# A change to a kernel

A Trainium2 kernel in raw Bass. Each change is traced through the code before it is run; then its result is given, and at the end why.

## The inputs

From the reference program:

~~~python
D_MODEL = 1024
BATCH = 1
SEQ = 512
DEPTH = 2
CHUNK = 64
Q_BLOCK = 128
N_MIXERS = 2
EPS = 1e-6
A_HEADS = 8
A_LAT = 128
IDX_HEADS = 8
IDX_DIM = 64
TOPK_MAX = 256
A_Q_COLS = A_HEADS * A_LAT
A_IN_COLS = A_Q_COLS + A_LAT + IDX_HEADS * IDX_DIM + IDX_DIM + IDX_HEADS
B_HEADS = D_MODEL // 256
B_DK = D_MODEL // B_HEADS
B_DV = 2 * B_DK
B_IN_COLS = 2 * D_MODEL + 2 * (B_HEADS * B_DV)
ROPE_BASE = 10000.0
D_FF = 2816
CONV_W = 3
N_A = (DEPTH + N_MIXERS - 1) // N_MIXERS
N_B = DEPTH // N_MIXERS
DEPTH_2 = 1
SG_WIDTH = 512
SG_GROUPS = 8
SG_GROUP_DIM = SG_WIDTH // SG_GROUPS
CHUNK_2 = 128
CV_WIDTH = 512
CV_KERNEL = 31
SB_HEADS = 8
SB_HEAD_DIM = 64
SB_WIDTH = SB_HEADS * SB_HEAD_DIM
N_BRANCH = 3
FFN_KERNEL = 3
IN_COLS = 2 * SG_WIDTH + 2 * CV_WIDTH + 3 * SB_WIDTH + N_BRANCH * D_MODEL
_drawn_inputs = setup_inputs
def setup_inputs(seed=0):
    out = dict(first_inputs(seed))
    for name, value in second_inputs(seed + 1).items():
        if name != "x":
            out[name + "_2"] = value
    return out
def setup_inputs(seed=0):
    import zlib
    import numpy as np
    out = dict(_drawn_inputs(seed))
    spreads = {}
    factors = {'a_q_g': 8.0,
     'a_k_g': 8.0,
     'b_out_g': 5.248,
     'f_conv_b': 4.351,
     'b_gate_2': 3.345,
     'sg_ln_g_2': 19.452,
     'sg_ln_b_2': 19.006,
     'cv_ln_g_2': 11.814,
     'cv_ln_b_2': 15.373,
     'q_norm_g_2': 61.638,
     'k_norm_g_2': 69.303,
     'sg_b_2': 6.705,
     'ln2_g_2': 5.458,
     'ffn_conv_b_2': 5.713}
    for name, (base, spread) in spreads.items():
        noise = np.random.default_rng([zlib.crc32(name.encode()), seed]).standard_normal(out[name].shape)
        drawn = base * np.exp(spread * noise) if base else spread * noise
        out[name] = __import__('jax').numpy.asarray(drawn.astype(out[name].dtype))
    for name, factor in factors.items():
        out[name] = (out[name] * factor).astype(out[name].dtype)
    return out
~~~

## The kernel

This version passes the check below. Parts that the changes do not touch are left out, as marked.

~~~python
from contextlib import ExitStack
import numpy as np
from itertools import chain
import concourse.bass as bass
from concourse import mybir
F = mybir.dt.float32
R = mybir.dt.float32r
I = mybir.dt.int32
ALU = mybir.AluOpType
ACT = mybir.ActivationFunctionType
AX = mybir.AxisListType
T = 512
# ... lines 13 to 21 left out
def weight_units():
    u = {}
    K8 = range(8)
    for j in range(4):
        u["aiq", j] = [("a_w_in", 0, k, 1152 + 128 * j, 128) for k in K8]
    u["aik",] = [("a_w_in", 0, k, 1664, 72) for k in K8]
    u["ac",] = [("a_w_in", 0, k, 1024, 128) for k in K8]
# ... lines 29 to 67 left out
    for key, blocks in weight_units().items():
# ... lines 69 to 72 left out
PARAMS = [("nm0", 8), ("nf0", 8), ("nm1", 8), ("nf1", 8), ("ln1", 8), ("ln2", 8), ("aq", 1), ("ak", 1),
          ("aiq", 1), ("aik", 1), ("bog", 16), ("cvw", 124), ("cvb", 4), ("cvg", 4), ("cvlb", 4),
# ... lines 75 to 111 left out
IQ_STATS = ["iq0", "iq1", "iq2", "iq3", "ik"]
class Plan:
    def __init__(self, mem, dram, counted=None, sems=None):
# ... lines 115 to 119 left out
        self.index = counted.index if counted else {}
# ... lines 121 to 126 left out
    def sig(self, name, key=None, by=1):
        n = self.count[name] = self.count.get(name, 0) + by
        self.value[name, key] = n
        return (self.sems[name] if self.sems else None), by
    def at(self, name, key=None):
        return (self.sems[name], self.known[name, key]) if self.sems else (None, 1)
    def take(self, ring, n, key):
        i = self.uses[ring] = self.uses.get(ring, -1) + 1
        self.user[ring, i] = key
        self.slot[ring, key] = i % n
        return i % n, self.user.get((ring, i - n))
    def freed(self, ring, key):
        return self.at(*self.end[ring, key]) if self.sems else (None, 1)
    def slot_of(self, ring, key):
        return self.slot.get((ring, key), 0)
# ... lines 142 to 154 left out
    def cut(self, name, a, n=T):
# ... lines 156 to 160 left out
    def hs(self):
        return [(self.H(k, 0), self.H(k, 1)) for k in range(8)]
# ... lines 163 to 172 left out
    def small(self, name, w):
        if name == "kst":
            return [self.m["SM"][:, 440 + k * 4:444 + k * 4] for k in range(3)]
        if name in IQ_STATS:
            base = 16 + 8 * IQ_STATS.index(name)
# ... lines 178 to 180 left out
        base = STATS.index(name) % 2 * 192
# ... lines 182 to 184 left out
    def ahead(self, key, early=False):
        return self.index[key] + 1 + (RING if early else LEAD)
def bank(P, e, key, hold=False):
    b = P.free[0] if P.longest_free else min(P.free, key=lambda x: (x - P.turn) % 8)
    P.free.remove(b)
    P.turn = b + 1
    prev = P.user.get(("ps", b))
# ... lines 192 to 214 left out
def hi_to(P, e, n):
    while P.hi_n < min(n, len(P.order)):
        i = P.hi_n
        P.hi_n += 1
        hi, lo, raw = w_parts(P, i)
        e.wait_ge(*P.at(f"w_in{i % STAGE}", i))
        if i >= RING:
            e.wait_ge(*P.at(*P.unit_end[i - RING]))
        e.activation(hi, raw, ACT.Copy).then_inc(*P.sig("w_hi", i))
# ... lines 224 to 230 left out
def unit(P, e, key, end):
    if key not in P.index:
        P.index[key] = len(P.order)
        P.order.append(key)
    if key not in P.begun:
        P.begun.add(key)
        e.wait_ge(*P.at("w_lo", P.index[key]))
    i = P.index[key]
    P.unit_end[i] = end
# ... lines 240 to 242 left out
def upper_unit(P, e, key, end):
    if key not in P.index:
        P.index[key] = len(P.order)
        P.order.append(key)
    i = P.index[key]
    e.wait_ge(*P.at("w_hi", i))
    P.unit_end[i] = end
# ... lines 250 to 256 left out
def feature(P, e, key, rows, of=None, off=0, ready=None, hold=False):
# ... lines 258 to 266 left out
    for u, key in enumerate(units):
# ... lines 268 to 282 left out
def stat_mm(P, e, name, n, row, src, ready, half=False, first=False):
# ... lines 284 to 300 left out
    for n, part in enumerate(rows):
        t = e.matmul(b, halves[:, 64 * row:64 * row + 128], part, start=n == 0, stop=n == 1)
    t.then_inc(*P.sig("spread", (name, row)))
def spread_mm(P, e, name, r, row, hold=False):
    b = bank(P, e, (name, "spread", row), hold)
    y = P.small(name, 4 * r)[1]
    e.wait_ge(*P.at("rstd", name))
    for j in range(4):
        l = y[:, j * r + row:j * r + row + 1].to_broadcast([128, 128])
        t = e.matmul(b[:, j * 128:(j + 1) * 128], l, P.con(C_ID), start=True, stop=True)
    t.then_inc(*P.sig("spread", (name, row)))
# ... lines 312 to 319 left out
def dve_rstd(P, e, name, r, n, last, norm=None):
# ... lines 321 to 349 left out
    e.activation(P.H(k, 0), P.X(k), ACT.Identity, scale=P.par(ph, k)).then_inc(*P.sig("h_hi", (ph, k)))
# ... lines 351 to 375 left out
def pe_sum(P, e, ph):
    bank(P, e, (ph, "sum"))
    stat_mm(P, e, ph, 1, 0, P.m["ACC"][:, :], ("acc", (ph, 7)), first=True)
def dve_norm(P, e, ph):
    dve_rstd(P, e, ph, 1, 1024, 0)
    a, y, _ = P.small(ph, 4)
# ... lines 382 to 391 left out
def pe_ffn(P, e, L, ph):
    def up(g):
        for p in range(*FFN_GROUPS[g]):
            for m in (p, FT + p):
                feature(P, e, ("up", L, m), P.hs(), ready=(lambda k: [("h_lo", (ph, k))]) if m == 0 else None)
                if m == 0:
                    pe_sum(P, e, ph)
                if m == 1:
                    spread_mm(P, e, ph, 1, 0)
# ... lines 401 to 411 left out
def act_ffn(P, e, L, ph, after, g_end, sc_end):
    fp = P.m["FP"]
    def up(g):
        for p in range(*FFN_GROUPS[g]):
            s = 2 * (p % 2)
            for m, slot in ((p, s), (FT + p, s + 1)):
                key = ("up", L, m)
                if p == 0 and slot == 0:
                    hi_to(P, e, P.ahead(key))
                    act_root(P, e, ph, 1)
                    hi_to(P, e, P.ahead(("up", L, 1)))
                    act_scale(P, e, ph, P.m["ACC"][:, :])
                    hi_to(P, e, P.ahead(("up", L, 1), True))
# ... lines 425 to 432 left out
                hi_to(P, e, P.ahead(key, True) + (1 if p in (1, 2, 3) else 0))
# ... lines 434 to 441 left out
    def down(g):
        for m in range(8):
            key = ("dn", L, g, m)
            hi_to(P, e, P.ahead(key))
# ... lines 446 to 510 left out
def pe_ret(P, e):
    def qk_part(h, part, z):
        feature(P, e, ("bqk", 8 * part + 2 * h + z), P.hs(),
# ... lines 514 to 517 left out
    for part in range(2):
        for z in range(2):
            qk_part(0, part, z)
            if (part, z) == (0, 0):
                pe_sum(P, e, "nm1")
            if (part, z) == (1, 0):
                spread_mm(P, e, "nm1", 1, 0)
    for h in range(4):
        for _ in tokens(P, e, ("bv", h), [("bv", h, u) for u in range(4)]):
            pass
        for j in range(4):
# ... lines 529 to 537 left out
            feature(P, e, ("bg", 4 * h + j), P.hs())
# ... lines 539 to 552 left out
        def spread():
            for i in range(4):
                drop(P, ("ret", h, i))
            spread_mm(P, e, name, 1, 0, True)
# ... lines 557 to 580 left out
def act_ret(P, e, after, g_end):
    def cast(key):
        hi_to(P, e, P.ahead(key, True))
# ... lines 584 to 595 left out
    for part in range(2):
# ... lines 597 to 680 left out
        key = ("bg", 4 * h + j)
# ... lines 682 to 694 left out
    for part in range(2):
# ... lines 696 to 719 left out
        name = f"r{h}"
        for i in range(1, 4):
            dve_acc(P, e, name, i)
        for i in range(4):
            gated(h, i)
        if h == 3:
            add(2, 1, 0)
        dve_rstd(P, e, name, 1, 512, 0, "nm1")
        if h == 3:
            add(2, 1, 1)
            add(2, 2, 0)
        e.wait_ge(*P.at("spread", (name, 0)))
        def y_low(i):
            key = ("ry", h, i)
            e.wait_ge(*P.at("y_hi", (h, i)))
            e.tensor_tensor(r_y(P, h, i, 1), P.TMP(P.slot_of("TMP", key)), r_y(P, h, i, 0).bitcast(F), ALU.subtract).then_inc(
                *P.sig("y_lo", (h, i)))
            P.end["TMP", key] = ("y_lo", (h, i))
        for i in range(4):
            key = ("ry", h, i)
            t, prev = P.take("TMP", 2, key)
            e.wait_ge(*P.freed("TMP", prev))
            e.wait_ge(*P.at("r_gated", (h, i)))
            e.tensor_tensor(P.TMP(t), r_sil(P, i), P.ps((name, "spread", 0)), ALU.mult).then_inc(*P.sig("y_norm", (h, i)))
            if h == 3 and i in (1, 3):
                add(2, *((2, 1) if i == 1 else (3, 0)))
            if i:
                y_low(i - 1)
        P.end["ps", (name, "spread", 0)] = ("y_norm", (h, 3))
        y_low(3)
        if h == 3:
            add(2, 3, 1)
        if h < 3:
            turned(h + 1, 0)
            turned(h + 1, 1)
        for mp in range(1 if h == 2 else 4):
            for z in range(2):
                m = 2 * mp + z
                add(h, mp, z)
                if h == 3 and m:
                    dve_x(P, e, after, m - 1)
    dve_x(P, e, after, 7)
def pool_ret(P, e):
    lo_to(P, e, P.ahead(("bout", 3, 3), True))
S0 = 2560
D_SCO = {1: S0, 2: S0 + 256, 3: S0 + 640}
D_WRK = {1: S0 + 1152, 2: S0 + 1408, 3: S0 + 1792}
D_GROUPS = [(0, 0, "B"), (2, 0, "A"), (1, 0, "B"), (2, 1, "H"), (1, 1, "B"), (3, 0, "A"), (3, 1, "H"), (0, 1, "B")]
# ... lines 768 to 773 stand in the diff
def d_wi(P):
    return P.GF(2560)[64:72, :]
def d_ac(P):
    return P.sc(S0 + 2304)
def d_q(P, h, lo):
    return P.G(lo * 4096 + h * T)
def d_k(P, lo):
    return P.G(8192 + lo * T)
def d_iq(P, j, lo):
    return P.G(9216 + lo * 2048 + j * T)
def d_ik(P, lo):
    return P.G(13312 + lo * T)
def d_c(P, lo):
    return P.G(14336 + lo * T)
def d_pt(P, k, lo):
    qb, _, place = D_GROUPS[k // 4]
    z = {"A": P.G(9216 + lo * 2048, 2048), "B": P.G(15360 if lo else 13312, 1024),
         "H": P.m["H"][:, lo * 2048:lo * 2048 + 2048]}[place][:, 0:512 * (qb + 1)]
    return z.rearrange("p (k c) -> p k c", k=qb + 1)
def d_whole(k):
    return k // 4 < 5
def d_pt_whole(P, k):
    qb, _, place = D_GROUPS[k // 4]
    z = {"A": P.whole("G", 9216, 2048), "B": P.whole("G", 13312, 1024), "H": P.whole("H", 0, 2048)}[place]
    return z[:, 0:512 * (qb + 1)].rearrange("p (k c) -> p k c", k=qb + 1)
def d_c_whole(P):
    return P.sc(S0 + 2816)
def d_group_before(k):
    g = k // 4
    return max((f for f in range(g) if D_GROUPS[f][2] == D_GROUPS[g][2]), default=None)
def d_ms(P, i):
    return P.sc(i * T)
def d_pb(P, i):
    return P.sc((2 + i) * T) if i < 3 else P.GF(2048)
def d_col(P, i):
    return P.m["SM"][:, 424 + 4 * i:428 + 4 * i]
def d_dg(P, i):
    return P.GF(3072 + 128 * i, 128)
def d_root(P, qb, h):
    y = P.small("ast" if h < 4 else "bst", 16)[1]
    return y[:, 4 * qb + h % 4:4 * qb + h % 4 + 1]
def d_filled(n, first=False):
    at = 0
    for h, cuts in D_FILL:
        if n == (at if first else at + len(cuts)):
            return h
        at += len(cuts) + 1
def d_items(n, *stages):
    for d, part in stages:
        if 0 <= n - d < len(D_ITEMS):
            part(n - d, *D_ITEMS[n - d])
def pe_dsa(P, e):
# ... lines 826 to 828 left out
    def first_features():
        o, q = bank(P, e, ("aik",), True), bank(P, e, ("aiq", 0), True)
        wh, wl = unit(P, e, ("aik",), ("feat", ("aik",)))
        for k, (rh, rl) in enumerate(P.hs()):
            if k == 4:
                qh, ql = upper_unit(P, e, ("aiq", 0), ("feat", ("aiq", 0)))
                for n, (h, l) in enumerate(P.hs()[0:4]):
                    c = slice(128 * n, 128 * n + 128)
                    e.matmul(q, qh[:, c], h, start=n == 0, stop=False)
                    e.matmul(q, qh[:, c], l, start=False, stop=False)
            w = slice(72 * k, 72 * k + 72)
            e.wait_ge(*P.at("h_lo", ("nm0", k)))
            t = mm3(e, o[0:72, :], wh[:, w], wl[:, w], rh, rl, k == 0, k == 7)
        t.then_inc(*P.sig("feat", ("aik",)))
        drop(P, ("aik",))
        unit(P, e, ("aiq", 0), ("feat", ("aiq", 0)))
        for k, (rh, rl) in enumerate(P.hs()):
            c = slice(128 * k, 128 * k + 128)
            if k < 4:
                e.matmul(q, ql[:, c], rh, start=False, stop=False)
            else:
                t = mm3(e, q, qh[:, c], ql[:, c], rh, rl, False, k == 7)
        t.then_inc(*P.sig("feat", ("aiq", 0)))
        drop(P, ("aiq", 0))
    def key_stat():
        b, src = bank(P, e, ("ik", "sum")), P.SQ(P.slot_of("SQ", ("d", ("aik",))))
        e.wait_ge(*P.at("sq", ("d", ("aik",))))
        for j in range(4):
            t = e.matmul(b[:, j:j + 1], src[0:64, j * 128:(j + 1) * 128], P.m["CON"][0:64, C_ONE:C_ONE + 1],
                         start=j == 0, stop=True, skip_group_check=True)
        t.then_inc(*P.sig("stat", ("ik", 0)))
        P.end["SQ", ("d", ("aik",))] = ("stat", ("ik", 0))
    def query_stat(j):
        bank(P, e, (f"iq{j}", "sum"))
        stat(f"iq{j}", 2, 0, ("aiq", j), True, True)
    def index(j):
        if j == 0:
            e.wait_ge(*P.at("ix_lo", 4))
            e.wait_ge(*P.at("ik_copy"))
        e.wait_ge(*P.at("ix_lo", j))
        for qb in (1, 2, 3):
            n, c = 128 * (qb + 1), slice(128 * qb, 128 * qb + 128)
            for z in range(2):
                p = slice(64 * z, 64 * z + 64)
                o = bank(P, e, ("ix", j, z, qb))[:, 0:n]
                mm3(e, o, d_iq(P, j, 0)[p, c], d_iq(P, j, 1)[p, c], d_ik(P, 0)[p, 0:n], d_ik(P, 1)[p, 0:n], True,
                    True).then_inc(*P.sig("ix", (j, z, qb)))
    def weights_turn():
        o = bank(P, e, ("wi",))
        e.wait_ge(*P.at("wi_raw"))
        for j in range(4):
# ... lines 880 to 900 stand in the diff
    half_feature(P, e, ("aq", 0), P.hs(), keys)
    drop(P, ("ik", "spread", 0))
    bank(P, e, ("ast", "sum"), True)
    def first_query():
        stat("ast", 4, 0, ("aq", 0), False, True)
        spread_mm(P, e, "kst", 1, 0)
    half_feature(P, e, ("aq", 1), P.hs(), first_query)
    o = bank(P, e, ("ct",))
    e.wait_ge(*P.at("raw"))
    for j in range(4):
        t = e.transpose(o[:, 128 * j:128 * j + 128], d_ac(P)[:, 128 * j:128 * j + 128], P.con(C_ID))
    t.then_inc(*P.sig("c_turn"))
    half_feature(P, e, ("aq", 2), P.hs(), lambda: stat("ast", 4, 1, ("aq", 1), False, False))
    half_feature(P, e, ("aq", 3), P.hs(), lambda: stat("ast", 4, 2, ("aq", 2), False, False))
    fill = (h for h, cuts in D_FILL for _ in half_steps(P, e, ("aq", h), P.hs(), *cuts))
    def logits(k, qb, h):
        n, c = 128 * (qb + 1), slice(128 * qb, 128 * qb + 128)
        o = bank(P, e, ("lg", k))[:, 0:n]
        if k == 0:
            e.wait_ge(*P.at("k_lo"))
        if qb == (2 if h >= 4 else 0):
            e.wait_ge(*P.at("q_lo", h))
        mm3(e, o, d_q(P, h, 0)[:, c], d_q(P, h, 1)[:, c], d_k(P, 0)[:, 0:n], d_k(P, 1)[:, 0:n], True, True).then_inc(
            *P.sig("logits", k))
    def out_steps(m):
# ... lines 926 to 931 stand in the diff
            t = e.matmul(o[:, c], d_pb(P, k % 4)[:, c], d_dg(P, k % 4), start=True, stop=True)
        t.then_inc(*P.sig("p_turn", k))
    def values(k, qb, h):
        if h % 4 != 3:
            return
        s, c = h // 4, slice(128 * qb, 128 * qb + 128)
        o = bank(P, e, ("vl", qb, s))
        e.wait_ge(*P.at("p_hi" if d_whole(k) else "p_lo", k))
        if k == 3:
            e.wait_ge(*P.at("c_scaled"))
        if k == 23:
            e.wait_ge(*P.at("c_lo"))
        for kt in range(qb + 1):
            cc = slice(128 * kt, 128 * kt + 128)
            if d_whole(k):
                t = e.matmul(o, d_c_whole(P)[:, cc], d_pt_whole(P, k)[:, kt, :], start=kt == 0, stop=kt == qb)
                continue
            r = [d_pt(P, k, z)[:, kt, :] for z in (0, 1)]
            t = mm3(e, o, d_c(P, 0)[:, cc], d_c(P, 1)[:, cc], r[0], r[1], kt == 0, kt == qb)
        t.then_inc(*P.sig("values", k // 4))
    outputs = [(d_q(P, k, 0), d_q(P, k, 1)) for k in range(8)]
    outs = [out_steps(m) for m in range(2)]
    for n in range(D_STEPS):
        if n:
            d_items(n, (0, logits))
        next(fill, None)
        if n == 0:
            stat("ast", 4, 3, ("aq", 3), False, False)
            drop(P, ("ast", "sum"))
            d_items(n, (0, logits))
        h = d_filled(n - 2)
        if h == 4:
            bank(P, e, ("bst", "sum"), True)
        if h:
            stat("bst", 4, h - 4, ("aq", h), False, h == 4)
        if n == 12:
            drop(P, ("bst", "sum"))
        if n == D_STEPS - 4:
            e.wait_ge(*P.at("o_lo", (3, 0)))
            next(outs[0])
        d_items(n, (3, turn), (6, values))
    next(outs[1])
    e.wait_ge(*P.at("o_lo", (0, 1)))
    for out in outs:
        next(out)
    P.longest_free = False
    for m in range(2, 8):
        feature(P, e, ("aout", m), outputs)
def act_dsa(P, e, after):
    def cast(key, early=False):
        hi_to(P, e, P.ahead(key, early))
    def index_query(j):
        u = ("aiq", j)
        e.wait_ge(*P.at("feat", u))
        e.activation(d_iq(P, j, 0), P.ps(u), ACT.Identity, scale=P.par("aiq")).then_inc(*P.sig("ix_hi", j))
        act_square(P, e, ("d", u), P.ps(u), ("feat", u))
    def index(j):
        for qb in (1, 2, 3):
            for z in range(2):
                o = P.ps(("ix", j, z, qb))[:, 0:128 * (qb + 1)]
                e.wait_ge(*P.at("ix", (j, z, qb)))
                e.activation(o, o, ACT.Relu).then_inc(*P.sig("ix_relu", (j, z, qb)))
    def query(h):
        u = ("aq", h)
        e.wait_ge(*P.at("feat", u))
        if h >= 4:
            e.wait_ge(*P.at("q_lo", h - 4))
        if h == 0:
            e.wait_ge(*P.at("par_q", 1))
        e.activation(d_raw(P, h), P.ps(u), ACT.Identity, scale=P.par("aq")).then_inc(*P.sig("q_raw", h))
        act_square(P, e, ("d", u), P.ps(u), ("feat", u))
        P.end["ps", u] = ("sq", ("d", u))
        e.wait_ge(*P.at("q_raw", h))
        e.activation(d_q(P, h, 0), d_raw(P, h), ACT.Copy).then_inc(*P.sig("q_hi", h))
    u = ("aik",)
    cast(u)
    e.wait_ge(*P.at("feat", u))
    e.activation(d_ik(P, 0)[0:64, :], P.ps(u)[0:64, :], ACT.Identity, scale=P.par("aik")[0:64, :]).then_inc(
        *P.sig("ix_hi", 4))
    e.activation(d_wi(P), P.ps(u)[64:72, :], ACT.Copy, scale=float(8 ** -0.5 * 64 ** -0.5)).then_inc(*P.sig("wi_raw"))
# ... lines 1012 to 1020 stand in the diff
        act_root(P, e, f"iq{j}", 2)
        index(j)
        index_query(j + 1)
        cast(("aiq", j + 2) if j < 2 else ("ac",))
    act_root(P, e, "iq3", 2)
    index(3)
    e.wait_ge(*P.at("feat", ("ac",)))
    e.activation(d_ac(P), P.ps(("ac",)), ACT.Copy).then_inc(*P.sig("raw"))
    act_square(P, e, ("d", ("ac",)), P.ps(("ac",)), ("feat", ("ac",)))
    P.end["ps", ("ac",)] = ("sq", ("d", ("ac",)))
    cast(("aq", 0))
    act_root(P, e, "kst", 1)
    query(0)
    cast(("aq", 1))
    query(1)
    e.wait_ge(*P.at("k_n", 0))
    e.activation(d_k(P, 0), P.TMP(P.slot_of("TMP", ("k", 0))), ACT.Copy).then_inc(*P.sig("k_hi", 0))
    cast(("aq", 2))
    e.wait_ge(*P.at("c_scaled"))
    e.activation(d_c(P, 0), d_c_whole(P), ACT.Copy).then_inc(*P.sig("c_hi"))
    query(2)
    cast(("aq", 3))
    query(3)
    def logits(k, qb, h):
        n, cl = 128 * (qb + 1), d_col(P, k % 4)
        e.wait_ge(*P.at("lg_max", k))
        if k >= 4:
            e.wait_ge(*P.at("p_turn", k - 4))
        e.activation(d_pb(P, k % 4)[:, 0:n], d_ms(P, k % 2)[:, 0:n], ACT.Exp, bias=cl[:, 0:1], scale=-1.0,
                     accum_out=cl[:, 1:2]).then_inc(*P.sig("p_exp", k))
    def cut(k, qb, h):
        nk, hh = qb + 1, h % 4
        hi = (d_pt_whole(P, k) if d_whole(k) else d_pt(P, k, 0))[:, :, 128 * hh:128 * hh + 128]
        src = P.ps(("tn", k))[:, 0:nk * 128].rearrange("p (k c) -> p k c", k=nk)
        e.wait_ge(*P.at("p_turn", k))
        if hh == 0:
            g = d_group_before(k)
            if g is not None:
                e.wait_ge(*P.at("values", g))
            elif h >= 4:
                e.wait_ge(*P.at("feat", ("aq", 7)))
        e.activation(hi, src, ACT.Copy).then_inc(*P.sig("p_hi", k))
        if d_whole(k):
            P.end["ps", ("tn", k)] = ("p_hi", k)
    def values(k, qb, h):
        if h % 4 != 3:
            return
        s, c = h // 4, slice(128 * qb, 128 * qb + 128)
        hi = P.G(2048 * s, 2048).rearrange("p (h c) -> p h c", h=4)[:, :, c]
        e.wait_ge(*P.at("values", k // 4))
        e.activation(hi, P.ps(("vl", qb, s)).rearrange("p (h c) -> p h c", h=4), ACT.Copy).then_inc(
            *P.sig("o_hi", (qb, s)))
    for n in range(D_STEPS):
        if n == 0:
# ... lines 1075 to 1077 left out
        d_items(n, (4, cut), (0, logits), (6, values))
# ... lines 1079 to 1082 left out
    for m in range(8):
        cast(("aout", m))
        if m == 0:
            e.wait_ge(*P.at("values", 7))
        act_x(P, e, after, m, ("x", ("aout", m)))
def dve_dsa(P, e, after):
    def index_low(j):
        hi, lo, key, par = ((d_iq(P, j, 0), d_iq(P, j, 1), ("aiq", j), P.par("aiq")) if j < 4 else
                            (d_ik(P, 0)[0:64, :], d_ik(P, 1)[0:64, :], ("aik",), P.par("aik")[0:64, :]))
        src = P.ps(key) if j < 4 else P.ps(key)[0:64, :]
        e.wait_ge(*P.at("ix_hi", j))
        e.wait_ge(*P.at("sq", ("d", key)))
        e.scalar_tensor_tensor(lo, src, par, hi.bitcast(F), ALU.mult, ALU.subtract).then_inc(*P.sig("ix_lo", j))
        P.end["ps", key] = ("ix_lo", j)
# ... lines 1097 to 1114 left out
    def weights(j):
        dve_rstd(P, e, f"iq{j}", 2, 64, 0, "nm0")
        w = P.m["SM"][:, 384:416].rearrange("p (j h) -> p j h", j=4)[:, :, 2 * j:2 * j + 2]
        e.wait_ge(*P.at("rstd", f"iq{j}"))
        e.wait_ge(*P.at("wi", 0))
        e.tensor_tensor(w, w, P.small(f"iq{j}", 8)[1].rearrange("p (j r) -> p j r", j=4), ALU.mult).then_inc(
            *P.sig("wi", j + 1))
    def score(qb):
        n = 128 * (qb + 1)
        s, d = P.sc(D_SCO[qb], n), P.sc(D_SCO[qb] + 128 * qb, 128)
        if qb == 2:
            e.wait_ge(*P.at("spread", ("ik", 0)))
        e.wait_ge(*P.at("ix_sum", (qb, 7)))
        e.tensor_tensor(s, s, P.ps(("ik", "spread", 0))[:, 0:n], ALU.mult).then_inc(*P.sig("ix_score", qb))
        P.end["ps", ("ik", "spread", 0)] = ("ix_score", qb)
        e.wait_ge(*P.at("ix_score", qb))
        e.tensor_tensor(d, d, P.con(C_ADM), ALU.add).then_inc(*P.sig("tk", (qb, 0, 1)))
    def largest():
        m8 = P.m["SM"][:, 416:424]
        for qb in (2, 1, 3):
            n = 128 * (qb + 1)
            s, w = P.sc(D_SCO[qb], n), P.sc(D_WRK[qb], n)
            src = s
            for it in range(D_TOPK):
                e.wait_ge(*P.at("tk", (qb, it, 1)))
                e.max(m8, src).then_inc(*P.sig("tk", (qb, it, 0)))
                e.wait_ge(*P.at("tk", (qb, it, 0)))
                e.match_replace(w, m8, src, GONE).then_inc(*P.sig("tk", (qb, it + 1, 1)))
                src = w
                if it < D_TOPK - 1:
                    yield
            e.wait_ge(*P.at("tk", (qb, D_TOPK, 1)))
            e.tensor_scalar(w, w, 0.5 * GONE, NEG, ALU.is_gt, ALU.mult).then_inc(*P.sig("mask", qb))
            yield
    side = largest()
    def step(n):
        for _ in range(n):
            next(side, None)
    def negative(name):
        y = P.small(name, 16)[1]
        e.wait_ge(*P.at("rstd", name))
        e.tensor_scalar(y, y, -1.0, None, ALU.mult).then_inc(*P.sig("negative", name))
    index_low(4)
    index_low(0)
    dve_norm(P, e, "nm0")
    w = P.m["SM"][:, 384:416].rearrange("p (j h) -> p j h", j=4)
    e.wait_ge(*P.at("wi_turn"))
    e.wait_ge(*P.at("rstd", "nm0"))
    e.tensor_tensor(w, P.ps(("wi",))[:, 0:32].rearrange("p (j h) -> p j h", j=4),
                    P.m["SM"][:, 492:496].unsqueeze(2).to_broadcast([128, 4, 8]), ALU.mult).then_inc(*P.sig("wi", 0))
    P.end["ps", ("wi",)] = ("wi", 0)
    for j in range(4):
        if j == 0:
            dve_rstd(P, e, "ik", 1, 64, 0, "nm0")
        else:
            index_low(j)
        weights(j)
        sums(j)
    for qb in (2, 1, 3):
        score(qb)
    step(1)
    dve_rstd(P, e, "kst", 1, 128, 0, "nm0")
    step(5)
    i, prev = P.take("TMP", 2, ("k", 0))
    if prev is not None:
        e.wait_ge(*P.freed("TMP", prev))
    e.wait_ge(*P.at("spread", ("kst", 0)))
    e.wait_ge(*P.at("raw"))
    e.scalar_tensor_tensor(P.TMP(i), d_ac(P), P.par("ak"), P.ps(("kst", "spread", 0)), ALU.mult, ALU.mult).then_inc(
        *P.sig("k_n", 0))
    P.end["ps", ("kst", "spread", 0)] = ("k_n", 0)
    P.end["TMP", ("k", 0)] = ("k_lo", None)
    step(2)
    e.wait_ge(*P.at("c_turn"))
    e.tensor_tensor(d_c_whole(P).rearrange("p (j c) -> p j c", j=4), P.ps(("ct",)).rearrange("p (j c) -> p j c", j=4),
                    P.m["SM"][:, 492:496].unsqueeze(2).to_broadcast([128, 4, 128]), ALU.mult).then_inc(*P.sig("c_scaled"))
    P.end["ps", ("ct",)] = ("c_scaled", None)
    step(10)
    def logits(k, qb, h):
        n, cl = 128 * (qb + 1), d_col(P, k % 4)
        ms = d_ms(P, k % 2)[:, 0:n]
        e.wait_ge(*P.at("logits", k))
        if k >= 2:
            e.wait_ge(*P.at("p_exp", k - 2))
        if k >= 4:
            e.wait_ge(*P.at("p_turn", k - 4))
        if qb and h % 4 == 0:
            e.wait_ge(*P.at("mask", qb))
        if k in (0, 12):
            e.wait_ge(*P.at("negative", "bst" if k else "ast"))
        neg = P.sc(D_WRK[qb], n) if qb else P.con(C_ADM)
        e.tensor_tensor_reduce(ms, P.ps(("lg", k))[:, 0:n], neg, d_root(P, qb, h), 3e38, ALU.add, ALU.min,
                               cl[:, 0:1]).then_inc(*P.sig("lg_max", k))
        P.end["ps", ("lg", k)] = ("lg_max", k)
    def scale(k, qb, h):
        if k >= len(D_ITEMS) - 2:
            cl = d_col(P, k % 4)
            e.wait_ge(*P.at("p_exp", k))
            e.reciprocal(cl[:, 2:3], cl[:, 1:2]).then_inc(*P.sig("p_rec", k))
        elif k % 2:
            two = P.m["SM"][:, 424 + 4 * (k % 4 - 1):432 + 4 * (k % 4 - 1)].rearrange("p (i c) -> p i c", c=4)
            e.wait_ge(*P.at("p_exp", k))
            e.reciprocal(two[:, :, 2:3], two[:, :, 1:2]).then_inc(*P.sig("p_rec", k))
    def low(k, qb, h):
        if d_whole(k):
            return
        nk, hh = qb + 1, h % 4
        hi, lo = (d_pt(P, k, z)[:, :, 128 * hh:128 * hh + 128] for z in (0, 1))
        src = P.ps(("tn", k))[:, 0:nk * 128].rearrange("p (k c) -> p k c", k=nk)
        e.wait_ge(*P.at("p_hi", k))
        e.tensor_tensor(lo, src, hi.bitcast(F), ALU.subtract).then_inc(*P.sig("p_lo", k))
        P.end["ps", ("tn", k)] = ("p_lo", k)
    def values(k, qb, h):
        if h % 4 != 3:
            return
        s, c = h // 4, slice(128 * qb, 128 * qb + 128)
        hi, lo = (P.G(z * 4096 + 2048 * s, 2048).rearrange("p (h c) -> p h c", h=4)[:, :, c] for z in (0, 1))
        e.wait_ge(*P.at("o_hi", (qb, s)))
        e.tensor_tensor(lo, P.ps(("vl", qb, s)).rearrange("p (h c) -> p h c", h=4), hi.bitcast(F),
                        ALU.subtract).then_inc(*P.sig("o_lo", (qb, s)))
        P.end["ps", ("vl", qb, s)] = ("o_lo", (qb, s))
    for n in range(D_STEPS):
        if n < len(D_ITEMS) and D_ITEMS[n][0]:
            while ("mask", D_ITEMS[n][0]) not in P.value:
                step(1)
        if n == 0:
            dve_rstd(P, e, "ast", 4, 128, 3, "nm0")
            negative("ast")
        if n == 12:
# ... lines 1244 to 1250 stand in the diff
            dve_x(P, e, after, m - 1)
    dve_x(P, e, after, 7)
def pool_dsa(P, e):
    def cast(key):
        lo_to(P, e, P.ahead(key))
    def query(h):
        e.wait_ge(*P.at("q_hi", h))
        e.tensor_tensor(d_q(P, h, 1), d_raw(P, h), d_q(P, h, 0).bitcast(F), ALU.subtract).then_inc(*P.sig("q_lo", h))
    for key in [("aik",)] + [("aiq", j) for j in range(4)] + [("ac",), ("aq", 0)]:
        cast(key)
    query(0)
    cast(("aq", 1))
    query(1)
    e.wait_ge(*P.at("k_hi", 0))
    e.tensor_tensor(d_k(P, 1), P.TMP(P.slot_of("TMP", ("k", 0))), d_k(P, 0).bitcast(F), ALU.subtract).then_inc(
        *P.sig("k_lo"))
    cast(("aq", 2))
    e.wait_ge(*P.at("c_hi"))
    e.tensor_tensor(d_c(P, 1), d_c_whole(P), d_c(P, 0).bitcast(F), ALU.subtract).then_inc(*P.sig("c_lo"))
    query(2)
    cast(("aq", 3))
    query(3)
    for n in range(D_STEPS):
        alone = n - 1 >= len(D_ITEMS) - 2
        for k in (n - 1,) if alone else (n - 2, n - 1) if n % 2 == 0 else ():
            if not 0 <= k < len(D_ITEMS):
                continue
            cl = d_col(P, k % 4)
            if alone:
                e.wait_ge(*P.at("p_rec", k))
            elif k % 2 == 0:
                e.wait_ge(*P.at("p_rec", k + 1))
            if k >= 4:
                e.wait_ge(*P.at("p_turn", k - 4))
            e.tensor_scalar(d_dg(P, k % 4), P.con(C_ID), cl[:, 2:3], 1.0, ALU.mult, ALU.mult).then_inc(
                *P.sig("diag", k))
        if d_filled(n, True):
            cast(("aq", d_filled(n, True)))
        if d_filled(n):
            query(d_filled(n))
    for m in range(8):
        lo_to(P, e, P.ahead(("aout", m)))
def c_ya(P, k, lo):
    return P.G((k * 2 + lo) * T)
def c_cc(P, k, lo):
    return P.G(4096 + (k * 2 + lo) * T)
def c_qq(P, k, lo):
    return P.G(8192 + (k * 2 + lo) * T)
# ... lines 1299 to 1335 left out
C_ITEMS = [(pair, kt, hd) for pair in range(4) for kt in (3, 2, 1, 0) for hd in range(2)]
C_STEPS = len(C_ITEMS) + 3
C_FIRST = 3
def c_slots():
    places = [p for p in range(C_FIRST, 48) if p % 6 != 4][:C_STEPS]
    assert len(places) == C_STEPS
    return [places.index(p) if p in places else None for p in range(48)]
C_SLOT = c_slots()
def c_stage(n, d):
    if 0 <= n - d < len(C_ITEMS):
        pair, kt, hd = C_ITEMS[n - d]
        return n - d, pair, kt, hd, T - 128 * kt
def pe_gated(P, e):
    def conv_input(k):
        if k != 2:
            feature(P, e, ("cp", k), P.hs(), ready=(lambda j: [("h_lo", ("ln1", j))]) if k == 0 else None)
        if k == 0:
            pe_sum(P, e, "ln1")
        if k == 1:
            spread_mm(P, e, "ln1", 1, 0)
        feature(P, e, ("cgl", k), P.hs())
# ... lines 1357 to 1359 left out
    for _ in tokens(P, e, "sv", [("sv", u) for u in range(4)]):
        pass
    for m in range(4):
        feature(P, e, ("su", m), P.hs())
    feature(P, e, ("cp", 2), P.hs(), hold=True)
# ... lines 1365 to 1384 left out
    for m in range(8):
        feature(P, e, ("cqk", m), P.hs())
# ... lines 1387 to 1405 left out
    def pair(i):
        for m in C_PAIRS[2 * i:2 * i + 2]:
            if m == 0:
                e.wait_ge(*P.at("halves"))
            half_spread_mm(P, e, "cst", 2 * m, c_halves(P), [c_rows(P, lo) for lo in range(2)])
    pair(0)
# ... lines 1412 to 1414 left out
    pair(1)
    def logits(n):
# ... lines 1417 to 1427 left out
        for hd, (z, _, _) in enumerate(heads):
# ... lines 1429 to 1457 left out
    P.longest_free = True
    slots, place = iter(C_SLOT), [0]
    def last_rows():
        spread_mm(P, e, "cn", 1, 0)
        pair(2)
    early = {0: last_rows, 1: lambda: pair(3)}
# ... lines 1464 to 1469 left out
    for bi, acts, low in ((0, c_ya, "ya_lo"), (1, c_cc, "cc_lo"), (2, c_qq, "o_split")):
        for mp in range(4):
            for m in (2 * mp, 2 * mp + 1):
                half_feature(P, e, ("gate", bi, m), P.hs(), lambda: slot(bi))
# ... lines 1474 to 1480 left out
    P.longest_free = False
# ... lines 1482 to 1484 left out
def half_feature(P, e, key, rows, mid, at=4):
    for n, _ in enumerate(half_steps(P, e, key, rows, at)):
        if n == 0:
            mid()
def half_steps(P, e, key, rows, *cuts):
    o = bank(P, e, key, True)
    wh, wl = unit(P, e, key, ("feat", key))
    for n, (rh, rl) in enumerate(rows):
        if n in cuts:
            yield
        w = slice(128 * n, 128 * n + 128)
        t = mm3(e, o, wh[:, w], wl[:, w], rh, rl, n == 0, n == len(rows) - 1)
    t.then_inc(*P.sig("feat", key))
    drop(P, key)
    yield
def c_scale(P):
    return P.GF(0)
def act_gated(P, e, after):
    def cast(key, early=False):
        hi_to(P, e, P.ahead(key, early))
# ... lines 1505 to 1550 left out
        key = ("cqk", m)
# ... lines 1552 to 1564 left out
    def pair(i):
        for m in C_PAIRS[2 * i:2 * i + 2]:
            e.wait_ge(*P.at("cq_n", m))
            e.activation(c_qq(P, m, 0) if m < 4 else c_kk(P, m - 4, 0), P.X(m), ACT.Copy).then_inc(*P.sig("cq_hi", m))
# ... lines 1569 to 1577 left out
    pair(0)
# ... lines 1579 to 1583 left out
    pair(1)
# ... lines 1585 to 1592 left out
    pair(2)
    pair(3)
# ... lines 1595 to 1664 left out
        key = ("wo2", m)
        cast(key)
        act_x(P, e, after, m, ("x", key))
def dve_gated(P, e, after, sc_end):
# ... lines 1669 to 1697 left out
    def tick(n):
        for _ in range(n):
# ... lines 1700 to 1774 left out
    def pair(i):
        for m in C_PAIRS[2 * i:2 * i + 2]:
            o = P.X(m)
            e.wait_ge(*P.at("spread", ("cst", 2 * m)))
            e.wait_ge(*P.at("cq_raw", m))
            e.scalar_tensor_tensor(o, o, P.par("qn" if m < 4 else "kn"), P.ps(("cst", "spread", 2 * m)), ALU.mult,
                                   ALU.mult).then_inc(*P.sig("cq_n", m))
            P.end["ps", ("cst", "spread", 2 * m)] = ("cq_n", m)
# ... lines 1783 to 1802 left out
    pair(0)
# ... lines 1804 to 1809 left out
    pair(1)
    normed()
    pair(2)
    pair(3)
# ... lines 1814 to 1891 left out
def pool_gated(P, e):
    def cast(key, early=False):
        lo_to(P, e, P.ahead(key, early))
    for key in (("cp", 0), ("cgl", 0), ("cp", 1), ("cgl", 1)):
# ... lines 1896 to 1910 left out
    for key in (("su", 2), ("su", 3), ("cp", 2), ("cgl", 2)):
        cast(key)
    for m in range(4):
        e.wait_ge(*P.at("ya_hi", m))
        e.tensor_tensor(c_ya(P, m, 1), P.TMP(P.slot_of("TMP", ("sg", m))), c_ya(P, m, 0).bitcast(F),
                        ALU.subtract).then_inc(*P.sig("ya_lo", m))
    for key in [("cp", 3), ("cgl", 3)] + [("cqk", m) for m in range(8)] + [("cv", u) for u in range(3)]:
        cast(key)
    def pair(i):
        for m in C_PAIRS[2 * i:2 * i + 2]:
            hi, lo = (c_qq(P, m, z) if m < 4 else c_kk(P, m - 4, z) for z in range(2))
            e.wait_ge(*P.at("cq_hi", m))
            e.tensor_tensor(lo, P.X(m), hi.bitcast(F), ALU.subtract).then_inc(*P.sig("cq_lo", m))
    pair(0)
    cast(("cv", 3))
    pair(1)
    cast(("gate", 0, 0))
    pair(2)
    pair(3)
    for bi in range(3):
        for mp in range(4):
            cast(("gate", bi, 2 * mp))
            cast(("gate", bi, 2 * mp + 1))
            cast(("y", bi, mp))
            if bi == 0:
                e.wait_ge(*P.at("cc_hi", mp))
                e.tensor_tensor(c_cc(P, mp, 1), P.sc(mp * T), c_cc(P, mp, 0).bitcast(F), ALU.subtract).then_inc(
                    *P.sig("cc_lo", mp))
            if bi == 2:
                for z in range(2):
                    m = 2 * mp + z
                    e.wait_ge(*P.at("mg_hi", m))
                    e.tensor_tensor(c_mg(P, m, 1), P.X(m), c_mg(P, m, 0).bitcast(F), ALU.subtract).then_inc(
                        *P.sig("mg_lo", m))
    for m in range(8):
        cast(("wo2", m))
def pe_program(P, e):
    pe_dsa(P, e)
    pe_ffn(P, e, 0, "nf0")
    pe_ret(P, e)
    pe_ffn(P, e, 1, "nf1")
    pe_gated(P, e)
    pe_ffn(P, e, 2, "ln2")
def act_program(P, e):
    e.preload_act_table_set("sqrt_and_others")
    e.wait_ge(*P.at("par"))
    hi_to(P, e, 1)
    for k in range(8):
        act_x_hi(P, e, "nm0", k, (f"x_in{k}", k))
        if k == 3:
# ... lines 1961 to 1966 stand in the diff
    act_ffn(P, e, 1, "nf1", "ln1", ("feat", ("bout", 3, 3, 1)), [("y_lo", (3, 3))])
    for o, s in ((0, C_ID), (128, C_STRICT)):
        e.activation(P.m["CR"][:, o:o + 128], P.con(s), ACT.Copy).then_inc(*P.sig("cr", o))
    e.wait_ge(*P.at("con", "sums"))
    e.activation(P.cut("WS", 2816, 256), P.m["WS"][:, 2816:3072], ACT.Copy).then_inc(*P.sig("cr", "sums"))
    act_gated(P, e, "ln2")
    act_ffn(P, e, 2, "ln2", None, ("feat", ("wo2", 7)), [("cc_lo", 3), ("a_tri", 31)])
def dve_program(P, e):
    e.wait_ge(*P.at("par"))
    e.tensor_scalar(P.par("qn"), P.par("qn"), 0.125, None, ALU.mult).then_inc(*P.sig("par_q", 0))
    e.tensor_scalar(P.par("aq"), P.par("aq"), float(128 ** -0.5), None, ALU.mult).then_inc(*P.sig("par_q", 1))
    for k in range(8):
        dve_x_lo(P, e, "nm0", k)
    for k in range(1, 8):
        dve_acc(P, e, "nm0", k)
    e.wait_ge(*P.at("con"))
    dve_dsa(P, e, "nf0")
    dve_ffn(P, e, 0, "nf0", "nm1", [("p_turn", 31)])
    dve_ret(P, e, "nf1", [])
    dve_ffn(P, e, 1, "nf1", "ln1", [])
    dve_gated(P, e, "ln2", [("g_lo", (1, FT - 1))])
    dve_ffn(P, e, 2, "ln2", None, [("cc_lo", 3), ("a_tri", 31)])
def pool_program(P, e):
    lo_to(P, e, LEAD)
    e.wait_ge(*P.at("con"))
    pool_dsa(P, e)
    pool_ffn(P, e, 0)
    pool_ret(P, e)
    pool_ffn(P, e, 1)
    pool_gated(P, e)
    pool_ffn(P, e, 2)
def sp_program(P, e):
    def fp(L, before):
        for ev in before:
            e.wait_ge(*P.at(*ev))
        e.dma_start(P.m["FP"][:, :], P.d["fp"][L]).then_inc(*P.sig("fp", L, 16))
    def weights(key, more=1):
        load_to(P, e, P.index.get(key, 0) + more)
    e.dma_start(P.m["PAR"][:, :], P.d["par"]).then_inc(*P.sig("par", None, 16))
    load_to(P, e, 1)
    for k in range(8):
        e.dma_start(P.X(k), P.d["x"][128 * k:128 * k + 128, :]).then_inc(*P.sig(f"x_in{k}", k, 16))
        if k == 3:
            load_to(P, e, 2)
    e.dma_start(P.m["CON"][:, :], P.d["con"][:, 0:NCON]).then_inc(*P.sig("con", None, 16))
    weights(("aiq", 1))
    e.wait_ge(*P.at("ix_lo", 4))
    e.dma_start(P.G(13312, 1024)[64:128, :].bitcast(F), P.G(13312, 1024)[0:64, :].bitcast(F)).then_inc(*P.sig("ik_copy", None, 16))
# ... lines 2015 to 2066 left out
        for part in (pe_program, act_program, dve_program, pool_program, sp_program):
            part(counted, Blank())
        sems = {s: ctx.enter_context(nc.semaphore("s_" + s)) for s in counted.count}
        P = Plan(mem, dram, counted, sems)
# ... lines 2071 to 2076 left out
def layout(inputs):
# ... lines 2078 to 2080 left out
    for key, blocks in weight_units().items():
# ... lines 2082 to 2089 left out
    p = {"nm0": col(g["norm_mix_g"][0]), "nf0": col(g["norm_ffn_g"][0]), "nm1": col(g["norm_mix_g"][1]),
         "nf1": col(g["norm_ffn_g"][1]), "ln1": col(g["ln1_g_2"][0]), "ln2": col(g["ln2_g_2"][0]),
         "aq": col(g["a_q_g"][0]), "ak": col(g["a_k_g"][0]), "aiq": two(g["a_iq_g"][0]), "aik": two(g["a_ik_g"][0]),
# ... lines 2093 to 2095 left out
    par = np.concatenate([p[n] for n, _ in PARAMS], axis=1)
# ... lines 2097 to 2122 left out
~~~

## The check

Each version is built for the chip and then run in the instruction-level simulator with its race detector on. The run must end, and the outputs must be finite and agree with the reference within bounds. A version can fail by a data race, a semaphore race, a deadlock, NaN or inf, wrong values, a read of memory that it has not written, or a refusal by the build. The simulator fills memory that was never written with NaN and refuses most reads of bytes that still belong to an earlier tile.

## Change 1, to the kernel above

~~~diff
--- before.py
+++ after.py
@@ -768,6 +768,7 @@
 D_ITEMS = [(qb, h) for qb, s, _ in D_GROUPS for h in range(4 * s, 4 * s + 4)]
 D_STEPS = len(D_ITEMS) + 7
 D_TOPK = 16
+D_WARM = {8: 4, 10: 6, 14: 10}
 D_FILL = [(4, (3, 6)), (5, (3, 6)), (6, (4,)), (7, (4,))]
 def d_raw(P, h):
     return P.GF(h % 4 * T)
@@ -880,21 +881,19 @@
             t = e.matmul(o[:, 8 * j:8 * j + 8], d_wi(P)[:, 128 * j:128 * j + 128],
                          P.m["CON"][64:72, C_ID + 64:C_ID + 72], start=True, stop=True)
         t.then_inc(*P.sig("wi_turn"))
-    def pair(j):
-        query_stat(j)
-        if j == 3:
-            spread_mm(P, e, "ik", 1, 0, True)
-        index(j)
     P.longest_free = True
     first_features()
     e.wait_ge(*P.at("con"))
-    pe_sum(P, e, "nm0")
-    between = [weights_turn, key_stat, lambda: query_stat(0), lambda: index(0)]
-    for part, _ in zip(between, half_steps(P, e, ("aiq", 1), P.hs(), 2, 4, 6)):
-        part()
-    for j in (1, 2):
-        half_feature(P, e, ("aiq", j + 1), P.hs(), lambda: pair(j))
-    half_feature(P, e, ("ac",), P.hs(), lambda: pair(3))
+    def among(key, parts):
+        for part, _ in zip(parts.values(), half_steps(P, e, key, P.hs(), *parts)):
+            part()
+    def last_scales():
+        query_stat(3)
+        spread_mm(P, e, "ik", 1, 0, True)
+    among(("aiq", 1), {2: lambda: pe_sum(P, e, "nm0"), 4: weights_turn, 6: key_stat, 8: lambda: None})
+    among(("aiq", 2), {1: lambda: query_stat(0), 3: lambda: index(0), 6: lambda: query_stat(1), 8: lambda: None})
+    among(("aiq", 3), {1: lambda: index(1), 5: lambda: query_stat(2), 7: lambda: index(2), 8: lambda: None})
+    among(("ac",), {3: last_scales, 5: lambda: index(3), 8: lambda: None})
     def keys():
         bank(P, e, ("kst", "sum"))
         stat("kst", 1, 0, ("ac",), False, True)
@@ -926,6 +925,8 @@
         return half_steps(P, e, ("aout", m), outputs, 4)
     def turn(k, qb, h):
         o = bank(P, e, ("tn", k))
+        for _ in range(D_WARM.get(k, 0)):
+            e.matmul(o, d_k(P, 0)[:, 0:128], d_k(P, 0), start=True, stop=True)
         e.wait_ge(*P.at("diag", k))
         for kt in range(qb + 1):
             c = slice(kt * 128, kt * 128 + 128)
@@ -1012,9 +1013,9 @@
     i, prev = P.take("SQ", 2, ("d", u))
     e.wait_ge(*P.freed("SQ", prev))
     e.activation(P.SQ(i)[0:64, :], P.ps(u)[0:64, :], ACT.Square).then_inc(*P.sig("sq", ("d", u)))
-    cast(("aiq", 0))
     index_query(0)
     act_root(P, e, "nm0", 1)
+    cast(("aiq", 0))
     cast(("aiq", 1))
     act_root(P, e, "ik", 1)
     for j in range(3):
@@ -1244,7 +1245,7 @@
             dve_rstd(P, e, "bst", 4, 128, 3, "nm0")
             negative("bst")
         d_items(n, (5, low), (0, logits), (1, scale), (7, values))
-        step(2)
+        step(2 if n < 8 or n % 2 == 0 else 1)
     for m in range(8):
         dve_add_x(P, e, ("aout", m), m, None)
         if m:
@@ -1961,6 +1962,8 @@
             hi_to(P, e, 2)
     for k in range(8):
         act_x_sq(P, e, "nm0", k, (f"x_in{k}", k))
+        if k == 3:
+            hi_to(P, e, 3)
     act_dsa(P, e, "nf0")
     act_ffn(P, e, 0, "nf0", "nm1", ("feat", ("aout", 7)), [("p_exp", 31)])
     act_ret(P, e, "nf1", ("feat", ("dn", 0, 2, 7)))
~~~

### Trace

**Step 1. The diff, hunk by hunk.**
- `D_WARM = {8: 4, 10: 6, 14: 10}`: a new table, keyed by item.
- `pe_dsa`: `pair` goes and `among` comes. `pe_sum(P, e, "nm0")`, `weights_turn`, `key_stat`, `query_stat(j)` and `index(j)` move to other cuts. The order of PSUM bank takes changes.
- `turn`: extra matmuls into bank `("tn", k)`, reading `d_k(P, 0)`.
- `act_dsa`: `cast(("aiq", 0))` moves behind `act_root(P, e, "nm0", 1)`.
- `dve_dsa`: `step(2)` becomes 1 on odd n from 9 on.
- `act_program`: `hi_to(P, e, 3)` after the fourth `act_x_sq`.

**Step 2. Warm matmuls.** Do they read written bytes, and does their result survive? `d_k(P, 0)` is `G(8192)`, 512 wide. ACT writes it under `k_hi`. PE waited `e.wait_ge(*P.at("k_lo"))` at logits item 0, and Pool's `k_lo` waits `k_hi`. The probability planes in `G` start at `G(9216)` or higher and those of place `"H"` lie in `H`, so the bytes stay live. Each warm matmul fills 512 columns, one bank. The transposes follow on the same queue with `start=True` and overwrite columns `0:128*(qb+1)`, and only those columns are read. The PSUM page of the Trainium skill says matmuls start and complete in program order, so `p_turn` on the last one covers them all. These instructions are sound.

**Step 3. `among` and its generator.** Does each feature finish? For `("aiq", 1)` the cuts are 2, 4, 6, 8. `half_steps` yields at n=2, 4 and 6. No n equals 8, and the fourth yield is the final one, after `t.then_inc(*P.sig("feat", key))` and `drop(P, key)`. Four parts meet four yields. `("aiq", 2)`: 1, 3, 6, final. `("aiq", 3)`: 1, 5, 7, final. `("ac",)`: 3, 5, final, with three parts. `zip` draws the part first, so nothing is skipped. Each feature completes and drops its bank.

**Step 4. `pe_sum` now sits behind the weights of `aiq1`.** `half_steps` calls `unit`, which waits `w_lo` of index 2 before any `pe_sum`. ACT's `act_root(P, e, "nm0", 1)` needs that sum, and it now precedes `cast(("aiq", 0))`. Can ACT starve the weights? The added `hi_to(P, e, 3)` issues `w_hi` for index 2 beforehand. SP's `weights(("aiq", 1))` loads index 2 before its `ix_lo` wait. Should the ring recycle, the wait would be on an early `feat`, which does not need the squares. No cycle shows here.

**Step 5. Bank takes.** `P.longest_free = True` gives `b = P.free[0]`, a queue. A take without hold has no `drop` anywhere in the printed callers, so it goes back at once; a held one returns at `drop`. The body of `bank` after `prev = P.user.get(("ps", b))` is left out; `prev` is there so the new user can wait for the old user's `P.end`. Call the eight banks b0 to b7 in order of first take.

- `first_features`: `aik` b0, `aiq0` b1, both held, then dropped. Queue: b2..b7, b0, b1.
- `("aiq", 1)`: b2, held.
- cut 2, `(nm0, sum)`: b3. cut 4, `("wi",)`: b4. cut 6, `("ik", "sum")`: b5. Queue: b6, b7, b0, b1, b3, b4, b5.
- final: `drop` of `aiq1` appends b2. Queue: b6, b7, b0, b1, b3, b4, b5, b2.
- `("aiq", 2)`: b6, held.
- cut 1, `query_stat(0)`: b7, appended. Queue: b0, b1, b3, b4, b5, b2, b7.
- cut 3, `index(0)`: six takes, `for qb in (1, 2, 3)` and `for z in range(2)`: (0,1) b0, (1,1) b1, (0,2) b3, (1,2) b4, (0,3) b5, (1,3) b2.

The sixth product, `("ix", 0, 1, 3)`, takes the bank of `aiq1`.

**Step 6. When is each of those banks free?** b0: `ix_lo` 4. b1: `ix_lo` 0. b3, b4 and b5 are freed by DVE's norm, `("wi", 0)` and the `ik` rstd, all before DVE's `weights(0)`. Those five close. For b2 the release is `P.end["ps", key] = ("ix_lo", j)` with j=1. So PE holds `ix (0, 1, 3)` until `ix_lo` 1.

Who produces `ix_lo` 1? `index_low(1)` on DVE starts with `e.wait_ge(*P.at("ix_hi", j))`. `ix_hi` 1 comes from ACT's `index_query(1)`. In ACT's loop with j=0 the order is:

`act_root(P, e, f"iq{j}", 2)`, `index(j)`, `index_query(j + 1)`.

`index(0)` on ACT does `e.wait_ge(*P.at("ix", (j, z, qb)))` for all six, ending with (0, 1, 3). So ACT cannot reach `index_query(1)` before PE issues the product that waits for its result. DVE is shut in too: `index_low(1)` stands after `sums(0)`.

The cycle: PE waits `ix_lo` 1; DVE's `ix_lo` 1 waits `ix_hi` 1; ACT's `ix_hi` 1 waits `ix (0, 1, 3)`; that waits on PE.

**Step 7. Does the old order avoid it by the same count?** Old: `nm0` sum b2 before `aiq1` b3; `wi` b4, `ik` sum b5, `iq0` sum b6. `between` has four parts and three cuts, so `index(0)` runs after the final yield, with `aiq2` not yet taken. The queue is b7, b0, b1, b2, b4, b5, b6, b3. The six takes are b7, b0, b1, b2, b4, b5, and b3 (`aiq1`) is not reached. Its next user is the `iq1` sum, at the middle of `aiq2`, after all six products of `index(0)` were issued. The old program clears by two places. The new one loses them by holding a bank for `aiq2` and moving `aiq1` ahead of the `nm0` sum. The same rule applied to both sides therefore separates them.

**Step 8. Remaining places.** Square ring: the square of `aiq1` reuses the slot of `aik`, freed by `("stat", ("ik", 0))` in `key_stat`, now issued within `aiq1`; no trouble. `step(2 if n < 8 or n % 2 == 0 else 1)`: the loop `while ("mask", D_ITEMS[n][0]) not in P.value: step(1)` still forces each mask ahead of its readers, so the slower pace changes only time.

**Step 9. Weighing.** Only one fault was found. It does not depend on timing: the three queues are in order, and the bank assignment is fixed at build time. What remains open is the unprinted end of `bank` and `drop`; a release order other than a queue could move the sixth take. With `P.free[0]` named `longest_free`, a queue is what the printed lines show. The forecast is that PE, ACT and DVE stop in the first index product, with PE waiting for `ix_lo` 1.

Verdict before the run: it deadlocks (chance of passing: 10 in 100).

### Result

The version deadlocked.

~~~text
DeadlockException: Deadlock detected!
simulate(): machine quiescent with 43 timeline(s) still parked — deadlock:
  core 0 I-11253: parked on SemWait { wait: SyncWait { sync_type: semaphore, id: 103, ant_name: Some("s_ix"), wait_mode: sem_ge_imm, wait_value: Some(6), wait_reg: None }, receive_overhead_ns: 8 }
  core 0 I-14437: parked on SemWait { wait: SyncWait { sync_type: semaphore, id: 125, ant_name: Some("s_ix_relu"), wait_mode: sem_ge_imm, wait_value: Some(6), wait_reg: None }, receive_overhead_ns: 11 }
  core 0 I-18287: parked on SemWait { wait: SyncWait { sync_type: semaphore, id: 118, ant_name: Some("s_w_hi"), wait_mode: sem_ge_imm, wait_value: Some(6), wait_reg: None }, receive_overhead_ns: 35 }
[cut]
~~~

## Trying a fix

Steps 5 and 6 found it: `s_ix` 6 is ACT waiting for product (0, 1, 3), and `s_ix_relu` 6 is likely DVE's `sums(0)`. PE's line is cut. Moving `query_stat(0)` before `aiq1`'s drop puts that bank beyond the six takes.

~~~diff
--- before.py
+++ after.py
@@ -891,6 +891,7 @@
         query_stat(3)
         spread_mm(P, e, "ik", 1, 0, True)
-    among(("aiq", 1), {2: lambda: pe_sum(P, e, "nm0"), 4: weights_turn, 6: key_stat, 8: lambda: None})
-    among(("aiq", 2), {1: lambda: query_stat(0), 3: lambda: index(0), 6: lambda: query_stat(1), 8: lambda: None})
+    among(("aiq", 1), {2: lambda: pe_sum(P, e, "nm0"), 4: weights_turn, 6: key_stat, 7: lambda: query_stat(0),
+                       8: lambda: None})
+    among(("aiq", 2), {3: lambda: index(0), 6: lambda: query_stat(1), 8: lambda: None})
     among(("aiq", 3), {1: lambda: index(1), 5: lambda: query_stat(2), 7: lambda: index(2), 8: lambda: None})
     among(("ac",), {3: last_scales, 5: lambda: index(3), 8: lambda: None})
~~~

After the drop, `aiq2` and six products take seven banks; `aiq1`'s is eighth and goes to the `iq1` sum, after `index(0)`. The last product takes the `iq0` sum's bank, freed in `weights(0)`. `index(1)` likewise misses `aiq2`'s bank, `index(2)` has only banks of earlier products, and `index(3)` reaches `aiq3`'s after `ix_lo` 3. `query_stat(0)` needs only `aiq0`'s square. The left-out end of `bank` and faults hidden later remain the risk. Chance of passing: 86 in 100.

The patched version passed the check.

The run confirms that the patched version completes and passes; it was not run on a chip. The patch cures the fault by taking the `iq0` sum's bank before `aiq1`'s drop, and adds no wait. It gives up the change's cut 1 in `("aiq", 2)`; `index(0)` keeps cut 3. That `weights(0)` frees the `iq0` sum's bank, and that `query_stat(0)` needs only `aiq0`'s square, rest on left-out lines.

## Why change 1 failed

With `P.free[0]`, a new tile inherits the bank that has been free longest, together with its old user's release. The release of `("aiq", 1)` is `P.end["ps", key] = ("ix_lo", j)`, set in `index_low`. Before the change, the `iq0` sum was taken ahead of that drop and `("aiq", 2)` only after `index(0)`, so the six products stopped short of the bank.

A chip would hang too (not run): the Trainium skill's page on debugging hangs names unsatisfiable semaphore waits as a cause.

The trace in hindsight. The forecast was right, and by the right cause. Only step 9's words "in the first index product" are off: the stop is at the sixth product of `index(0)`, as step 6 has it. Step 6 decided it, on step 5's count. The message agrees with the queue order that step 9 left open, and the patched version, which moves only `query_stat(0)` and with it the take of one bank, passes.

Step 7 is false in one clause: "moving `aiq1` ahead of the `nm0` sum". A dropped bank joins at the back, eighth of eight in both versions, and the patched version passes with that move kept. The two lost places are the held `aiq2` bank and the `iq0` sum, both taken between the drop and the sixth product. The patched version gives back the second, and one place is enough.

Steps 5 and 6 rest on the left-out end of `bank` and bodies of `dve_rstd` and `sums`. Step 4's remark on ring recycling is a guess.

To carry over. When a change reorders takes from a longest-free PSUM bank queue, recount which earlier tile each take inherits, and check that this tile's release does not stand, on any in-order engine, behind work that needs the new take. Count the takes and holds between a bank's drop and its reuse.
